# A change to a kernel

A Trainium2 kernel in raw Bass. Each change is traced through the code before it is run; then its result is given, and at the end why.

## The inputs

From the reference program:

~~~python
D_MODEL = 1024
BATCH = 1
SEQ = 256
DEPTH = 2
N_META = 16
N_A_LAYERS = DEPTH // 2
N_B_LAYERS = DEPTH - N_A_LAYERS
POOL_WINDOWS = (2, 4, 8, 16)
POOL_GROUP = D_MODEL // len(POOL_WINDOWS)
SB_HEADS = 16
SB_HEAD_DIM = D_MODEL // SB_HEADS
Q_BLOCK = 128
PEER_HEADS = 8
PEER_N_KEYS = 128
PEER_N_EXPERTS = PEER_N_KEYS * PEER_N_KEYS
PEER_TOPK = 16
PEER_QUERY_DIM = 256
PEER_HALF = PEER_QUERY_DIM // 2
PEER_CHUNK = 16
EPS = 1e-6
DEPTH_2 = 1
MEM_LEN = 256
MOBA_HEADS = 8
MOBA_HEAD_DIM = 64
MOBA_BLOCK = 256
MOBA_TOPK = 3
MOBA_Q_CHUNK = 32
RET_HEADS = 4
RET_QK_DIM = 128
RET_V_DIM = 128
RET_CHUNK = 128
ROPE_BASE = 10000.0
MEM_HEADS = 4
MEM_HEAD_DIM = 128
REL_BUCKETS = 32
REL_MAX_DIST = 2048
D_FF = 2816
CONV_WIDTH = 3
NEG_INF = -1e30
MOBA_W = MOBA_HEADS * MOBA_HEAD_DIM
RET_QK_W = RET_HEADS * RET_QK_DIM
RET_V_W = RET_HEADS * RET_V_DIM
MEM_W = MEM_HEADS * MEM_HEAD_DIM
IN_SPLIT_AT = tuple(int(s) for s in np.cumsum(IN_SIZES)[:-1])
D_IN = int(sum(IN_SIZES))
def setup_inputs(seed=0):
    out = dict(first_inputs(seed))
    for name, value in second_inputs(seed + 1).items():
        if name != "x":
            out[name + "_2"] = value
    return out
def setup_inputs(seed=0):
    import zlib
    import numpy as np
    out = dict(_drawn_inputs(seed))
    spreads = {}
    factors = {'kv_norm': 2.816,
     'k_norm': 5.648,
     'q_norm': 5.212,
     'g_mix_2': 4.879,
     'ret_gn_gain_2': 8.0,
     'g_mem_2': 8.0,
     'g_ffn_2': 14.77,
     'conv_b_2': 15.024,
     'g_final_2': 8.096,
     'rel_bias_2': 3.389}
    for name, (base, spread) in spreads.items():
        noise = np.random.default_rng([zlib.crc32(name.encode()), seed]).standard_normal(out[name].shape)
        drawn = base * np.exp(spread * noise) if base else spread * noise
        out[name] = jnp.asarray(drawn.astype(out[name].dtype))
    for name, factor in factors.items():
        out[name] = (out[name] * factor).astype(out[name].dtype)
    return out
~~~

## The kernel

This version passes the check below. Parts that the changes do not touch are left out, as marked.

~~~python
from contextlib import ExitStack
import numpy as np
import concourse.bass as bass
from concourse import mybir
D = 1024
SEQ = 256
META = 16
LTOK = SEQ + META
DC = D // 128
EPS = 1e-6
NEG = -1e30
EXPERTS = 128 * 128
# ... lines 13 to 16 left out
RET_DK = 128
# ... lines 18 to 68 left out
for _name, _n in [("mix0", 8), ("mix1", 8), ("kvn", 8), ("gmix", 8), ("gmem", 8), ("gffn", 8),
                  ("knorm", 1), ("qnorm", 1), ("convb", 44), ("convw", 132)]:
    COL[_name] = _at
    _at += _n
NCOL = _at
CST = {}
_at = 0
for _name, _n in [("ident", 128), ("tri", 128), ("ones", 128), ("iota", 16), ("sel", 16), ("valid", 384)]:
    CST[_name] = _at
    _at += _n
# ... lines 79 to 85 stand in the diff
NCS2 = _at
def program(nc, xin, metain, units, cols, cst, cs2, poolm, bc_rows, peer_u, peer_v, mem, rel, out):
    fp32 = mybir.dt.float32
    bf16 = mybir.dt.bfloat16
# ... lines 90 to 96 left out
    with ctx:
# ... lines 98 to 100 left out
        def S(name):
            if name not in sems:
                sems[name] = ctx.enter_context(nc.semaphore(name))
            return sems[name]
# ... lines 105 to 124 left out
        with ExitStack() as shared:
            r0 = shared.enter_context(nc.sbuf_tensor("ring_r", [128, R * 1024], fp32r))
            r1 = shared.enter_context(nc.sbuf_tensor("a1_r", [128, A1W], fp32r))
            r2 = shared.enter_context(nc.sbuf_tensor("a2_r", [128, A2W], fp32r))
            r3 = shared.enter_context(nc.sbuf_tensor("late_r", [128, 4096], fp32r))
        wring = sb("wring", [128, R, 1024])
        a1 = sb("a1", [128, A1W])
# ... lines 132 to 134 left out
        late = sb("late", [128, 4096])
        free2 = [0]
        def take2(n, at=None):
# ... lines 138 to 152 left out
        SMALL = free2[0]
# ... lines 154 to 196 left out
        keys0 = late[:, 0:2048]
        kept = late[:, :].rearrange("p (n d) -> p n d", d=1024)
        early = sb("early", [128, 896])
        tsb = sb("tsb", [128, 32])
        bcG = late[:, 2688:3200]
        oh2 = late[:, 3200:3712]
        def cs2_(name, a=0, n=128):
            at = CS2[name] + a
# ... lines 205 to 215 stand in the diff
        free2[0] = SMALL
        xH, xL = [r2[:, o:o + 2048].rearrange("p (c t) -> p c t", t=SEQ) for o in (SMALL, SMALL + 2048)]
        take2(4096)
        w_hi = [r2[:, SMALL + 4096 + i * 1024:SMALL + 5120 + i * 1024] for i in range(WH)]
# ... lines 220 to 222 left out
        pw = take2(2048).rearrange("p (b n) -> p b n", b=2)
        spare = take2(1024)
        mrg = [a2[:, 0:1024], spare]
        memx = pw
        up_cv = a2[:, pw_at:pw_at + 1024].rearrange("p (b k t) -> p b k t", b=2, k=2)
        aT = a2[:, pw_at + 1024:pw_at + 1536].rearrange("p (b t) -> p b t", b=2)
        kmT = h[:, 2, :].rearrange("p (j t) -> p j t", t=SEQ)
        vmem = hn[:, 2, :].rearrange("p (t d) -> p t d", t=2)
        keys1 = [h[:, 2, :], hn[:, 2, :]]
        xflat = xT[:, :, :].rearrange("p c t -> p (c t)")
        zs = [[xflat[:, 0:1024], xflat[:, 1024:2048]], [a1[:, 4096 - 1024:4096], a1[:, 11264:12288]],
              [hn[:, 0, :], hn[:, 1, :]]]
        bcL = bcF[:, :]
        ps = ctx.enter_context(nc.psum_tensor("ps", [128, 8, 512], fp32))
# ... lines 237 to 285 left out
        IN_T = [8, 9, 10, 11, 12, 13, 14, 15, 0, 1, 2, 3, 4, 5, 6, 7, 16, 17, 18, 19]
# ... lines 287 to 295 left out
            return 16 + SLOTS <= n < 16 + 3 * SLOTS and (n - 16) % SLOTS < ACT_FROM and (n - 16) % SLOTS % 3 == 0
        pe_slots, dve_slots, act_slots = [0], [0], [0]
        for n in range(16 + 4 * SLOTS):
            pe_slots.append(pe_slots[-1] + (not on_dve(n)))
# ... lines 300 to 305 stand in the diff
            return slice(a * 512, (a + 1) * 512)
        block = ctx.enter_context(nc.Block())
        @block.sync
        def _(sp):
            for t, (c0, P) in enumerate(TILES[:2]):
                sp.dma_start(h[:, t, :], xin[c0:c0 + P, :]).then_inc(S("ld_h"), 16)
            sp.dma_start(h[0:META, 2, :], metain).then_inc(S("ld_h"), 16)
            sp.dma_start(poolP.rearrange("p g s t -> p (g s t)"), poolm).then_inc(S("ld_p"), 16)
            sp.dma_start(cstc[:, :], cst).then_inc(S("ld_c"), 16)
            sp.dma_start(colc[:, :], cols).then_inc(S("ld_c"), 16)
            for n in range(N_RING):
                if n == 2:
                    sp.dma_start(bcP, bc_rows[2:3, :].to_broadcast([128, D])).then_inc(S("ld_s"), 16)
                    sp.dma_start(bcF[:, :], bc_rows[0:1, :].to_broadcast([128, D])).then_inc(S("ld_f"), 16)
                    for m in range(2):
                        sp.dma_start(keys0[:, m * 1024:(m + 1) * 1024], units[KEYS0 + m, :, :]).then_inc(S("ld_k"), 16)
                if n == U0["wqA"]:
                    sp.dma_start(early[:, 0:128], cs2[:, CS2["flip"]:CS2["flip"] + 128]).then_inc(S("ld_e"), 16)
                    sp.dma_start(early[:, 128:896], cs2[:, CS2["bucket"]:NCS2]).then_inc(S("ld_e"), 16)
# ... lines 325 to 331 stand in the diff
                    sp.dma_start(bcL, bc_rows[4:5, :].to_broadcast([128, D])).then_inc(S("ld_s"), 16)
                if n == U0["oA"]:
                    sp.wait_ge(S("turned"), AT["kvA"][3] + 2)
                    for m in range(2):
                        sp.dma_start(keys1[m], units[KEYS1 + m, :, :]).then_inc(S("ld_k"), 16)
                if n == U0["mem_k"]:
                    sp.wait_ge(S("eidx"), tk_number(1, 1, 4))
                    sp.dma_start(memx[:, :, :], mem.rearrange("(t p) d -> p t d", p=128)).then_inc(S("ld_mem"), 16)
                if n in early_at:
                    sp.dma_start(early_at[n], units[in_dram[n], :, :]).then_inc(loaded(n)[0], 16)
                    continue
                if n in KEPT:
                    if n < U0["wqB"]:
                        sp.wait_ge(S("sc0_pe"), PEER_H + 1)
                        sp.dma_start(weights(n)[:, 0, :], units[in_dram[n], :, :]).then_inc(S("kept"), 16)
                    continue
                i = ring_no[n]
                if i >= R:
                    sp.wait_ge(S("w_used"), ring_units[i - R] + 1)
                sp.dma_start(wring[:, i % R, :], units[in_dram[n], :, :]).then_inc(S(f"w{i % R}"), 16)
            for t in range(2):
                for a in range(2):
                    sp.wait_ge(S("fin"), 2 * t + a + 1)
                    sp.dma_start(out[t * 128:(t + 1) * 128, half(a)], hn[:, t, half(a)]).then_inc(S("stored"), 16)
            sp.wait_ge(S("stored"), 64)
# ... lines 357 to 401 left out
        def _(pe):
            owed = {}
            def claim(*banks):
                for b in banks:
                    if b in owed:
                        pe.wait_ge(*owed.pop(b))
            def owe(sem, val, *banks):
                for b in banks:
                    owed[b] = (S(sem), val)
# ... lines 411 to 474 left out
            pe.wait_ge(S("pw"), 2)
# ... lines 476 to 604 left out
            def front(i, bg):
# ... lines 606 to 666 left out
                tokens_out(lambda c, c0, P: xTq[:, c, :], [i], DC, "q_raw", first=i,
                           between=lambda c: at("q", c, DC, "qe"))
# ... lines 669 to 681 left out
                tokens_out(lambda c, c0, P: oT[:, c, 0:P], [i], DC, "wo_h", first=i,
                           between=lambda c: at("o", c, DC, "oe"))
# ... lines 684 to 691 left out
            def stick(i, tick):
# ... lines 693 to 705 left out
                def after(p):
                    n = 8 * i + p
                    sp_ = t_of(p, nk * 256).rearrange("p (r k n) -> p r k n", r=2, k=nk)
                    pe.wait_ge(S("sp"), n + 1)
# ... lines 710 to 718 left out
                def values(p):
                    n = 8 * i + p
                    w_ = z_of(p, nk * 256).rearrange("p (r k n) -> p r k n", r=2, k=nk)
# ... lines 722 to 754 left out
            def by_parts(dst, x, w, start, stop):
                for m, (a, b) in enumerate([(x[0], w[0]), (x[0], w[1]), (x[1], w[0])]):
                    last = nc.tensor.matmul(dst, a, b, start=start and m == 0, stop=stop and m == 2)
                return last
            def split_cols_unit(b, xs, second=None):
                wh, wl = split_unit()
                claim(b)
                for c in range(DC):
                    if c == 4 and second:
                        pe.wait_ge(S("x_low"), second)
                    e = slice(c * 128, (c + 1) * 128)
# ... lines 766 to 779 stand in the diff
                if c == 0:
                    claim(b0, b0 + 1, b0 + 2, b0 + 3)
                wh, wl = split_unit()
                for t in range(2):
                    for j in range(2):
                        e = slice(j * 512, (j + 1) * 512)
                        last = by_parts(ps[:, b0 + 2 * t + j, :], [x[:, t * 128:(t + 1) * 128] for x in lhs(c)],
# ... lines 787 to 790 left out
            def split_tokens_apart(lhs, cs, chunks, b0, ready=None):
                parts = []
                if cs[0] == 0:
                    claim(b0, b0 + 1, b0 + 2, b0 + 3)
                for t in range(2):
                    if ready:
                        pe.wait_ge(S("x_low"), ready + t)
                    for i, c in enumerate(cs):
# ... lines 799 to 801 left out
                        for j in range(2):
                            e = slice(j * 512, (j + 1) * 512)
                            last = by_parts(ps[:, b0 + 2 * t + j, :], [x[:, t * 128:(t + 1) * 128] for x in lhs(c)],
# ... lines 805 to 809 left out
            def turn(src, t, b0, chunks, sem):
# ... lines 811 to 847 left out
                last = nc.tensor.matmul(ps[:, j, :], cs2_("flip"),
                                        pw.rearrange("p b n -> p (b n)")[:, j * 512:(j + 1) * 512],
                                        start=True, stop=True)
# ... lines 851 to 856 left out
            def ahead(i, t):
                n, u, b0 = SPLIT0 + i, i % 4, (0, 4)[i // 4]
# ... lines 859 to 863 left out
                if u == 0:
                    claim(b0 + t)
                for c in range(2):
                    e = slice(c * 512, (c + 1) * 512)
                    last = by_parts(ps[:, b0 + t, :], [x[:, 2 * u + c, t * 128:t * 128 + 128] for x in (xH, xL)],
# ... lines 869 to 877 left out
            for i in range(AHEAD):
                if i == 2:
                    pe.wait_ge(S("x_low"), X_PARTS["n2B"] + 2)
# ... lines 881 to 899 stand in the diff
                claim(b)
                nc.tensor.matmul(ps[:, b, 0:256], qkT[:, 12 + hd, 0:128], qkT[:, 8 + hd, :], start=True, stop=True)
                nc.tensor.matmul(ps[:, b, 256:384], qkT[:, 12 + hd, 128:256], qkT[:, 8 + hd, 128:256],
                                 start=True, stop=True).then_inc(S("rs_pe"), 1)
                owe("rs_sb", hd + 1, b)
            def ret_values():
                pe.wait_ge(S("vr_ev"), 2)
                pe.wait_ge(S("rs_sb"), 4)
                claim(6, 7)
                for hd in range(4):
                    e = slice(hd * 128, hd * 128 + 128)
                    sT = mrg[hd // 2][:, (hd % 2) * 384:(hd % 2) * 384 + 384]
                    nc.tensor.matmul(ps[:, 6, e], sT[:, 0:128], vtok[:, 1, 0, e], start=True, stop=True)
                    nc.tensor.matmul(ps[:, 7, e], sT[:, 128:256], vtok[:, 1, 0, e], start=True, stop=False)
                    nc.tensor.matmul(ps[:, 7, e], sT[:, 256:384], vtok[:, 1, 1, e], start=False, stop=True)\
                        .then_inc(S("ry_pe"), 1)
                owe("ry_ps", 1, 6, 7)
            def soft_s(n):
                b = n % 2
                claim(b)
                if n < 8:
                    c, r = n // 2, slice(64 * (n % 2), 64 * (n % 2) + 64)
                    nc.tensor.matmul(ps[:, b, 0:128], qkT[r, c, 0:128], qkT[r, 4 + c, 0:128], start=True, stop=True)
                    nc.tensor.matmul(ps[:, b, 128:384], qkT[r, c, 128:256], qkT[r, 4 + c, :], start=True, stop=True)\
                        .then_inc(S("ss_pe"), 1)
                else:
                    for t in range(2):
                        last = nc.tensor.matmul(ps[:, b, t * 256:(t + 1) * 256],
                                                qkT[:, 16 + n - 8, t * 128:(t + 1) * 128], kmT[:, n - 8, :],
                                                start=True, stop=True)
# ... lines 930 to 936 stand in the diff
                if n < 8:
                    order = [(0, 0), (1, 128), (2, 256)]
                else:
                    order = [(0, 0), (2, 128), (1, 256), (3, 384)]
                for src, dst in order:
                    last = nc.tensor.transpose(ps[:, b, dst:dst + 128], p_[:, src * 128:(src + 1) * 128], ident)
# ... lines 943 to 973 stand in the diff
                    ret_values()
                if j == 18:
                    soft_s(0)
            for n in range(12):
# ... lines 978 to 990 stand in the diff
            soft_o(11)
            for k, after in enumerate([("y_low", 8), ("yr_low", 2), ("y_low", 12)]):
                pe.wait_ge(S(after[0]), after[1])
# ... lines 994 to 1003 left out
            merged = lambda c: (xH[:, c, :], xL[:, c, :])
# ... lines 1005 to 1015 left out
            for j in range(2 * FFC):
                split_cols_unit(j % 6, (xH, xL), X_PARTS["n3"] + 4 if j == 0 else None)
# ... lines 1018 to 1025 left out
        def _(act):
# ... lines 1027 to 1038 left out
            def t_out(tag, tiles, dst, scale=1.0, tb=6):
                for n, t in enumerate(tiles):
                    c0, P = TILES[t]
                    act.wait_ge(S("turned"), AT[tag][3] + n + 1)
                    nc.scalar.activation(dst(c0, P), ps2(tb).rearrange("p (c n) -> p c n", n=128)[:, :, 0:P],
                                         ACT.Copy, scale=scale).then_inc(S("turned_out"), 1)
            def tokens_ev(units_done, tiles, dst, sem, func=ACT.Copy, b0=0):
                act.wait_ge(S("w_used"), units_done)
                for n, t in enumerate(tiles):
                    nc.scalar.activation(dst(t), ps2(b0 + 2 * n, TILES[t][1]), func).then_inc(S(sem), 1)
# ... lines 1049 to 1063 left out
            def coef(t, k, n):
                c, p = slice(k % 8, k % 8 + 1), pe_slots[n]
                act.wait_ge(S("gelu"), n + 1)
                nc.scalar.activation(cga[:, c], gel[:, c], ACT.Copy, scale=gates[t][:, k:k + 1]).then_inc(S("cga"), 1)
# ... lines 1068 to 1071 left out
                nc.scalar.activation(diag[:, p % ND, 0:W], unit_mat, ACT.Copy, scale=cga[:, c]).then_inc(S("diag_a"), 1)
# ... lines 1073 to 1081 left out
            def x_row(t):
                nc.scalar.activation(ps2(4), hT(t), ACT.Copy).then_inc(S("x_row"), 1)
            def y_out(t, m):
                act.wait_ge(S("y_pe"), m)
                nc.scalar.activation(hh(t), ps2(META_BANK if t == 2 else 6, TILES[t][1]), ACT.Copy).then_inc(S("y"), 1)
# ... lines 1087 to 1100 left out
            def scores_out(hd, tiles):
                e = slice(256 * hd, 256 * hd + 256)
                for t in tiles:
                    if t == 2:
                        nc.scalar.activation(s_meta[0:META, e], ps[0:META, 3, 0:256], ACT.Copy).then_inc(S("scM"), 1)
# ... lines 1106 to 1156 left out
            def front(i, bg):
# ... lines 1158 to 1163 left out
                def rstd_64(sums, ln, n, done):
                    act.preload_act_table_set("natural_log_exp_and_others")
                    nc.scalar.activation(sums, sums, ACT.Ln, bias=eps[:, :], scale=1.0 / 64).then_inc(S(ln), 1)
                    act.wait_ge(S(ln), n)
                    nc.scalar.activation(sums, sums, ACT.Exp, scale=-0.5).then_inc(S(done), 1)
# ... lines 1169 to 1194 left out
                for n, t in enumerate(kvt):
                    P, k0 = TILES[t][1], (256 if t == 2 else 128 * t)
                    act.wait_ge(S("kt_pe"), 2 * i + n + 1)
                    nc.scalar.activation(kT[:, :, k0:k0 + P], ps2((2, 0)[n]).rearrange("p (c n) -> p c n", n=128)[:, :, 0:P],
                                         ACT.Copy, scale=gcol("knorm")).then_inc(S("k_norm"), 1)
# ... lines 1200 to 1210 left out
                def query_raw(b):
                    act.wait_ge(S("w_used"), U0["wq" + X] + 4 * b + 4)
                    nc.scalar.activation(s_sb1[:, 512 * b:512 * b + 512], ps[:, b, :], ACT.Copy).then_inc(S("q1_raw"), 1)
# ... lines 1214 to 1235 left out
            def stick(i, tick):
# ... lines 1237 to 1244 left out
                def weights(p):
                    n = 8 * i + p
                    w_ = z_of(p, nk * 256)
                    act.wait_ge(S("dd"), n + 1)
                    nc.scalar.activation(w_, w_, ACT.Exp).then_inc(S("w"), 1)
                def out_(p):
                    n = 8 * i + p
                    act.wait_ge(S("o_pe"), n + 1)
                    nc.scalar.activation(oT[:, p, :], ps[:, 3, 384:512], ACT.Copy).then_inc(S("o_ev"), 1)
# ... lines 1254 to 1271 left out
            def w_high(n):
                if SPLIT0 <= n < N_RING:
# ... lines 1274 to 1276 left out
                    nc.scalar.activation(high(n), weights(n)[:, 0, :], ACT.Copy).then_inc(S("w_high"), 1)
            def x_high(tag, t, c0=0, c1=DC, done=1):
                act.wait_ge(S("turned_out"), AT[tag][3] + done)
                nc.scalar.activation(xH[:, c0:c1, t * 128:(t + 1) * 128],
                                     xT[:, c0:c1, t * 128:(t + 1) * 128], ACT.Copy).then_inc(S("x_high"), 1)
# ... lines 1282 to 1295 left out
            for j in range(4):
                bg.to(SIDE["mem_k"] + 3 * (j + 1))
                act.wait_ge(S("w_used"), U0["mem_k"] + j + 1)
                nc.scalar.activation(kmT[:, j, :], ps[:, j % 2, 0:256], ACT.Copy).then_inc(S("km_ev"), 1)
            bg.to(SIDE["trev"])
            act.wait_ge(S("w_used"), U0["mem_v"] + 4)
            for t in range(2):
                nc.scalar.activation(vmem[:, t, :], ps[:, 2 + t, :], ACT.Copy).then_inc(S("vm_ev"), 1)
            bg.to(SIDE["n2"])
            act.wait_ge(S("trev_sb"), 1)
            act.dma_start(trev_d, pw[0:8, 0, 0:384]).then_inc(S("trev_d"), 16)
# ... lines 1307 to 1314 left out
            bg.to(SIDE["flip"] + 3)
            act.wait_ge(S("flip_pe"), 1)
            nc.scalar.activation(biasT.rearrange("p h y -> p (h y)"), ps[:, 0:4, :].rearrange("p b n -> p (b n)"),
                                 ACT.Copy).then_inc(S("bias"), 1)
# ... lines 1319 to 1330 left out
            def in_v(k, name, b0, sem, func=ACT.Copy):
                act.wait_ge(S("w_used"), U0[name] + 4)
                for t in range(2):
                    nc.scalar.activation(vtok[:, k, t, :], ps[:, b0 + t, :], func).then_inc(S(sem), 1)
# ... lines 1335 to 1340 left out
                w_high(SPLIT0 + i)
            in_v(0, "va", 6, "va_ev")
            n0 = U0["qr"]
# ... lines 1344 to 1350 stand in the diff
                act.wait_ge(S("nmx"), n + 1)
                if n >= 2:
                    act.wait_ge(S("pt_pe"), n - 1)
                if n < 8:
                    spans, src, scale = [(0, 128), (128, 384)], p_, 1.0
                else:
                    spans, src, scale = [(0, 256), (256, 512)], ps[:, n % 2, :], RET_DK ** -0.5
                for t, (a, b) in enumerate(spans):
                    col = 8 * (n % 2) + t
# ... lines 1360 to 1371 stand in the diff
                    c, r = n // 2, slice(64 * (n % 2), 64 * (n % 2) + 64)
                    dst = yH[r, 0, c, :]
# ... lines 1374 to 1380 stand in the diff
                w_high(n0 + 2 * n + 2)
                if n == 0:
                    act.wait_ge(S("var_ready"), AT["ry"][1] + 1)
                    nc.scalar.activation(tsb[:, 16:24], tsb[:, 16:24], ACT.Ln).then_inc(S("k_ln"), 1)
                    act.wait_ge(S("k_ln"), 3)
                    nc.scalar.activation(tsb[:, 16:24], tsb[:, 16:24], ACT.Exp, scale=-0.5).then_inc(S("std_ready"), 1)
# ... lines 1387 to 1390 left out
                if n:
                    soft_oev(n - 1)
                if n in YR_AT:
# ... lines 1394 to 1406 stand in the diff
            for k in range(3):
                for c in range(4):
                    w_high(n0 + 4 * k + c + 2)
                    if c < 2:
                        act.wait_ge(S("z_ev"), 4 * k + 4)
                        nc.scalar.activation(zs[k][c], zs[k][c], ACT.Sigmoid).then_inc(S("z_sig"), 1)
            for t in range(2):
                act.wait_ge(S("mg_pe"), t + 1)
                nc.scalar.activation(xH[:, :, t * 128:(t + 1) * 128],
                                     ps2(4 + 2 * t).rearrange("p (c n) -> p c n", n=128), ACT.Copy)\
# ... lines 1417 to 1422 left out
            for t in range(2):
                for a in range(2):
                    act.wait_ge(S("out_h"), 2 * t + a + 1)
                    square_half(h[:, t, half(a)], t, a, 17 + t)
# ... lines 1427 to 1433 left out
            def a_high(j):
                act.wait_ge(S("a_T"), j + 1)
                nc.scalar.activation(aH[:, j, :], aT[:, j % 2, :], ACT.Copy).then_inc(S("a_high"), 1)
            n0 = U0["up"]
            for j in range(FFC):
                for k in range(2):
# ... lines 1440 to 1444 left out
                    nc.scalar.activation(up_cv[:, j % 2, k, :], ps[:, (2 * j + k) % 6, 0:256], ACT.Identity,
                                         scale=gcol("convw", 88 + m), bias=gcol("convb", m)).then_inc(S("cv0"), 1)
# ... lines 1447 to 1460 left out
        def _(dve):
# ... lines 1462 to 1471 left out
            def rstd(tag, src, dst, n_wait, width):
                if n_wait:
                    dve.wait_ge(S("squared"), AT[tag][0] + n_wait)
                v.tensor_scalar(dst, src, 1.0 / width, EPS, ALU.mult, ALU.add).then_inc(S("var_ready"), 1)
# ... lines 1476 to 1509 left out
            for u in range(2):
                dve.wait_ge(*loaded(u))
                w4 = weights(u)[:, 0, :].rearrange("p (g c d) -> p g c d", g=2, c=2)
                v.tensor_tensor(w4, w4, bcP[:, 512 * u:512 * u + 512].rearrange("p (g d) -> p g d", g=2)
                                .unsqueeze(2).to_broadcast([128, 2, 2, 256]), ALU.mult).then_inc(S("pw"), 1)
# ... lines 1515 to 1740 left out
            def stick(i, tick):
# ... lines 1742 to 1754 left out
                def softplus(p):
# ... lines 1756 to 1758 left out
                    v.scalar_tensor_tensor(t_, z_, 0.0, t_, ALU.max, ALU.add).then_inc(S("sp"), 1)
# ... lines 1760 to 1783 left out
            def w_low(n):
                if SPLIT0 <= n < N_RING:
                    dve.wait_ge(S("w_high"), n - SPLIT0 + 1)
                    v.tensor_tensor(low(n), weights(n)[:, 0, :], high(n), ALU.subtract).then_inc(S("w_low"), 1)
            def x_low(t):
                e = slice(t * 128, (t + 1) * 128)
                dve.wait_ge(S("x_high"), 1)
                v.tensor_tensor(xL[:, :, e], xT[:, :, e], xH[:, :, e], ALU.subtract).then_inc(S("x_low"), 1)
# ... lines 1792 to 1819 left out
            def scaled_halves(t, col):
                for a in range(2):
                    v.tensor_scalar(hn[:, t, half(a)], h[:, t, half(a)], rs[:, col:col + 1], None, ALU.mult)\
# ... lines 1823 to 1828 left out
            def x_low_half(tag, t, a, done):
                e = slice(t * 128, (t + 1) * 128)
                dve.wait_ge(S("x_high"), X_PARTS[tag] + done)
                v.tensor_tensor(xL[:, 4 * a:4 * a + 4, e], xT[:, 4 * a:4 * a + 4, e], xH[:, 4 * a:4 * a + 4, e],
                                ALU.subtract).then_inc(S("x_low"), 1)
            dve.wait_ge(S("vsum"), pe_slots[16 + 4 * SLOTS])
            v.tensor_copy(h[:, 1, half(1)], ps[:, 7, :]).then_inc(S("y"), 1)
            dve.wait_ge(S("squared"), AT["n2B"][0] + 1)
            v.tensor_copy(h[:, 1, half(0)], ps[:, 6, :]).then_inc(S("y"), 1)
# ... lines 1838 to 1845 left out
            def c2(name, a=0, n=256):
                return cs2_(name, a, n)
            def rotate(j):
# ... lines 1849 to 1856 stand in the diff
                dve.wait_ge(S("rs_pe"), hd + 1)
                v.tensor_tensor(mrg[hd // 2][:, (hd % 2) * 384:(hd % 2) * 384 + 384], ps[:, 4 + hd % 2, 0:384],
                                c2("decay", 384 * hd, 384), ALU.mult).then_inc(S("rs_sb"), 1)
            y3 = hn[:, 0, :].rearrange("p (g e) -> p g e", e=128)
# ... lines 1861 to 1866 left out
            for t in range(2):
                dve.wait_ge(S("sg"), t + 1)
                v.tensor_tensor(vtok[:, 2, t, :], ps[:, 4 + t, :], vtok[:, 2, t, :], ALU.mult).then_inc(S("gr_ev"), 1)
# ... lines 1870 to 1875 stand in the diff
                    rotate(j - 3)
                if 12 <= j < 16:
                    decayed(j - 12)
# ... lines 1879 to 1886 left out
            def soft_l(n):
                p_ = pw[:, n % 2, :]
# ... lines 1889 to 1906 left out
            def soft_n(n):
                p_ = pw[:, n % 2, :]
# ... lines 1909 to 1919 left out
            def soft_y(n):
                dve.wait_ge(S("y_high"), n + 1)
                if n < 8:
                    c, r = n // 2, slice(64 * (n % 2), 64 * (n % 2) + 64)
                    hi, lo = yH[r, 0, c, :], yL[r, c, :]
# ... lines 1925 to 1931 stand in the diff
            link(v.tensor_reduce(var, q3, AX, ALU.add))
            v.tensor_scalar(var, var, 1.0 / 128, EPS, ALU.mult, ALU.add).then_inc(S("var_ready"), 1)
            for n in range(12):
                w_low(n0 + 2 * n + 2)
                soft_n(n)
                if n - 1 in YR_AT:
# ... lines 1938 to 1944 stand in the diff
                w_low(n0 + 2 * n + 3)
                if n:
                    soft_y(n - 1)
# ... lines 1948 to 1952 left out
                if n == 2:
                    dve.wait_ge(S("gr_ev"), 2)
                    for t in range(2):
                        v.tensor_tensor(y4[:, t, :], y4[:, t, :], vtok[:, 2, t, :], ALU.mult).then_inc(S("x_ready"), 1)
            soft_y(11)
            n0 = U0["br"]
            for k in range(3):
                for c in range(4 if k < 2 else 2):
                    w_low(n0 + 4 * k + c + 2)
                for t in range(2):
# ... lines 1963 to 1971 left out
                    if k == 0:
                        v.tensor_tensor(mrg[t], P2, zs[k][t], ALU.mult).then_inc(S("br0_ps"), 1)
                    else:
                        v.tensor_tensor(zs[k][t], P2, zs[k][t], ALU.mult).then_inc(S(f"br{k}_ps"), 1)
# ... lines 1976 to 1983 left out
            for t in range(2):
                e = slice(t * 128, (t + 1) * 128)
                dve.wait_ge(S("x_high"), X_PARTS["mg"] + 1 + t)
                v.tensor_tensor(xL[:, :, e], ps2(4 + 2 * t).rearrange("p (c n) -> p c n", n=128), xH[:, :, e],
                                ALU.subtract).then_inc(S("x_low"), 1)
# ... lines 1989 to 1992 left out
            def add_t(n, sem, t, units_done, b0):
# ... lines 1994 to 2058 left out
def _n(w):
# ... lines 2060 to 2062 left out
def _pack_units(a):
# ... lines 2064 to 2066 left out
    up = np.stack([_t(w_up[:, :DFF]), _t(w_up[:, DFF:])], axis=1).reshape(-1, 128, 1024)
    keys = [a["peer_keys"][l].reshape(2, 8, 128, 128).transpose(0, 3, 1, 2).reshape(2, 128, 1024) for l in range(2)]
    kv, wq = a["w_kv"], a["peer_wq"]
    front = [_n(kv[:, :D]), _n(kv[:, D:]), _n(a["w_q"][0]), _n(a["w_o"][0]), _t(wq[1]), keys[1]]
    parts = [
        a["pool_w"][0].reshape(2, 2, 2, 128, 256).transpose(0, 3, 1, 2, 4).reshape(2, 128, 1024),
# ... lines 2073 to 2076 left out
        _n(a["w_br_attn_2"][0]), _n(a["w_br_ret_2"][0]), _n(a["w_br_mem_2"][0]), _n(a["w_out_2"][0]), up,
        _n(a["w_down_2"][0])]
    return np.ascontiguousarray(np.concatenate(parts, axis=0))
def _cols(v):
    return v.reshape(-1, 128).T
def _pack_cols(a):
    two = lambda g: np.concatenate([g, g]).reshape(128, 1)
    cw = a["conv_w_2"][0]
    return np.ascontiguousarray(np.concatenate(
        [_cols(a["norm_mix"][0]), _cols(a["norm_mix"][1]), _cols(a["kv_norm"]), _cols(a["g_mix_2"][0]),
         _cols(a["g_mem_2"][0]), _cols(a["g_ffn_2"][0]), two(a["k_norm"]), two(a["q_norm"][0]),
         _cols(a["conv_b_2"][0]), _cols(cw[0]), _cols(cw[1]), _cols(cw[2])], axis=1))
def _constants():
    f = np.float32
    i = np.arange(128)
    valid = np.zeros((128, 384), f)
    future = np.where(i[:, None] < i[None, :], 0.0, NEG)
    valid[:, 128:256] = future
    valid[META:, 256:384] = NEG
    c1 = [np.eye(128), (i[:, None] >= i[None, :]), np.ones((128, 128)), np.tile(np.arange(16), (128, 1)),
# ... lines 2097 to 2103 stand in the diff
    sin = np.concatenate([-np.sin(ang), np.sin(ang)]).astype(f)
    scale = f(RET_DK ** -0.5)
    decay = np.zeros((128, 4, 384))
    for hd in range(4):
        lg = np.log1p(-2.0 ** (-5.0 - hd))
        for a, (j0, i0, n) in {0: (0, 0, 256), 256: (128, 128, 128)}.items():
            diff = (i0 + np.arange(n))[None, :] - (j0 + i)[:, None]
            decay[:, hd, a:a + n] = np.where(diff >= 0, np.exp(lg * np.maximum(diff, 0)), 0.0)
    dist = 255 - np.arange(384)
    d = np.maximum(dist, 1).astype(f)
    large = 16 + (np.log(d / f(16)) / f(np.log(2048 / 16)) * f(16)).astype(np.int32)
    bucket = np.where(dist < 16, np.maximum(dist, 0), np.minimum(large, 31))
    hot = np.zeros((128, 384))
    hot[bucket, np.arange(384)] = 1.0
# ... lines 2118 to 2124 stand in the diff
        for t in range(LTOK):
            lo = max(0, t - w + 1)
            pool[g, lo:t + 1, t] = 1.0 / min(t + 1, w)
            pool[g, t, t] -= 1.0
    pool = pool[:, order][:, :, order]
    poolm = np.zeros((128, 4, 3, LTOK), f)
    for s, (c0, P) in enumerate(TILES):
        poolm[0:P, :, s, :] = pool[:, c0:c0 + P, :].transpose(1, 0, 2)
    return cst, cs2, poolm.reshape(128, -1)
def kernel(**inputs):
    import concourse.bacc as bacc
    from concourse.bass_utils import run_bass_kernel_spmd
    a = {k: np.asarray(v) for k, v in inputs.items()}
    cst, cs2, poolm = _constants()
    bc = np.zeros((5, D), np.float32)
    bc[0], bc[1], bc[2] = a["norm_ffn"][0], a["norm_ffn"][1], a["pool_scale"][0]
    bc[3, 0:512], bc[4] = a["ret_gn_gain_2"][0], a["g_final_2"]
    arrays = {
        "xin": a["x"][0], "metain": a["meta_tokens"], "units": _pack_units(a), "cols": _pack_cols(a),
        "cst": cst, "cs2": cs2, "poolm": poolm, "bc_rows": bc,
        "peer_u": a["peer_u"].reshape(2 * EXPERTS, D), "peer_v": a["peer_v"].reshape(2 * EXPERTS, D),
        "mem": a["mem_2"][0], "rel": a["rel_bias_2"]}
    arrays = {k: np.ascontiguousarray(v) for k, v in arrays.items()}
# ... lines 2148 to 2150 left out
    args.append(nc.dram_tensor("result", (SEQ, D), mybir.dt.float32, kind="ExternalOutput").ap())
# ... lines 2152 to 2154 left out
~~~

## The check

Each version is built for the chip and then run in the instruction-level simulator with its race detector on. The run must end, and the outputs must be finite and agree with the reference within bounds. A version can fail by a data race, a semaphore race, a deadlock, NaN or inf, wrong values, a read of memory that it has not written, or a refusal by the build. The simulator fills memory that was never written with NaN and refuses most reads of bytes that still belong to an earlier tile.

## Change 1, to the kernel above

~~~diff
--- before.py
+++ after.py
@@ -79,7 +79,7 @@
 NCST = _at
 CS2 = {}
 _at = 0
-for _name, _n in [("swap", 128), ("flip", 128), ("cosq", 256), ("sinq", 256), ("cosk", 256), ("sink", 256),
+for _name, _n in [("flip", 128), ("cosq", 256), ("sinq", 256), ("cosk", 256), ("sink", 256),
                   ("decay", 4 * 384), ("bucket", 384), ("future", 384)]:
     CS2[_name] = _at
     _at += _n
@@ -205,11 +205,11 @@
             if name in ("flip", "bucket", "future"):
                 at -= CS2["flip"] if name == "flip" else CS2["bucket"] - 128
                 return early[:, at:at + n]
-            at -= 0 if name == "swap" else 128
             return late[:, at:at + n]
         qkT = a1[:, 0:5120].rearrange("p (j t) -> p j t", t=SEQ)
         yL = r1[:, 0:5120].rearrange("p (j t) -> p j t", t=SEQ)
         vtok = a1[:, 5120:8192].rearrange("p (k t d) -> p k t d", k=3, t=2)
+        turned_sides = a1[:, 12288:13312].rearrange("p (n t) -> p n t", t=SEQ)
         yH = r1[:, 8192:11264].rearrange("p (k c t) -> p k c t", k=3, c=4)
         aH, aL = [r1[:, o:o + FFC * SEQ].rearrange("p (j t) -> p j t", t=SEQ) for o in (0, FFC * SEQ)]
         WH = 3
@@ -300,6 +300,8 @@
             dve_slots.append(dve_slots[-1] + on_dve(n))
             act_slots.append(act_slots[-1] + on_act(n))
         META_BANK = 2
+        Z_BANKS = [(3, 5), (6, 7)]
+        YR_BANKS = (6, 7)
         X_PARTS = {"n2A": 0, "n2B": 1, "mg": 3, "n3": 5}
         COL2 = {14: 21, 17: 22, 18: 23, 19: 24, 20: 25}
         def half(a):
@@ -325,7 +327,6 @@
                     sp.dma_start(tsb[0:32, 0:8], rel).then_inc(S("ld_e"), 16)
                 if n == SPLIT0 + R + AHEAD:
                     sp.wait_ge(S("w_used"), SPLIT0 + AHEAD)
-                    sp.dma_start(late[:, 0:128], cs2[:, 0:128]).then_inc(S("ld_m"), 16)
                     sp.dma_start(late[:, 128:2688], cs2[:, CS2["cosq"]:CS2["bucket"]]).then_inc(S("ld_m"), 16)
                     sp.dma_start(bcG, bc_rows[3:4, 0:512].to_broadcast([128, 512])).then_inc(S("ld_m"), 16)
                 if n == U0["in_z"]:
@@ -766,14 +767,16 @@
                     last = by_parts(ps[:, b, 0:SEQ], (wh[:, e], wl[:, e]), [x[:, c, :] for x in xs],
                                     c == 0, c == DC - 1)
                 used(last)
-            def split_halves_unit(u, b0):
+            def split_halves_unit(u, banks, between=None):
                 if u == 0:
-                    claim(b0, b0 + 1)
+                    claim(*banks)
                 wh, wl = split_unit()
                 for c in range(2):
                     e = slice(c * 512, (c + 1) * 512)
+                    if c and between:
+                        between()
                     for t in range(2):
-                        last = by_parts(ps[:, b0 + t, :], [x[:, 2 * u + c, t * 128:t * 128 + 128] for x in (xH, xL)],
+                        last = by_parts(ps[:, banks[t], :], [x[:, 2 * u + c, t * 128:t * 128 + 128] for x in (xH, xL)],
                                         (wh[:, e], wl[:, e]), u + c == 0, u + c == 4)
                 used(last)
             def split_tokens_unit(lhs, c, chunks, b0):
@@ -881,19 +884,11 @@
                 used(ahead(i, 1))
             owe("vr_ev", 2, 0, 1)
             for u in range(2, 4):
-                split_halves_unit(u, 4)
+                split_halves_unit(u, (4, 5))
             owe("gr_ev", 2, 4, 5)
             for u in range(4):
-                split_halves_unit(u, 6)
+                split_halves_unit(u, (6, 7))
             owe("va_ev", 2, 6, 7)
-            def swap(j):
-                b = 4 + j % 2
-                pe.wait_ge(S("iT_ev"), j + 1)
-                pe.wait_ge(S("ld_m"), 48)
-                claim(b)
-                nc.tensor.matmul(ps[:, b, 0:256], cs2_("swap"), qkT[:, 8 + j, :], start=True, stop=True)\
-                    .then_inc(S("sw_pe"), 1)
-                owe("rot_ps", j + 1, b)
             def ret_scores(hd):
                 b = 4 + hd % 2
                 pe.wait_ge(S("rot"), 4 + hd + 1)
@@ -930,7 +925,7 @@
                     last.then_inc(S("ss_pe"), 1)
                 owe("ss_ps", n + 1, b)
             def soft_t(n):
-                b = 2 + n % 2
+                b = 2
                 p_ = pw[:, n % 2, :]
                 pe.wait_ge(S("pn"), n + 1)
                 claim(b)
@@ -943,31 +938,28 @@
                 last.then_inc(S("pt_pe"), 1)
                 owe("pt_ev", n + 1, b)
             def soft_o(n):
-                b = 4 + n % 2
                 pT_ = pw[:, n % 2, 512:1024]
                 pe.wait_ge(S("pt_ev"), n + 1)
-                claim(b)
+                claim(4)
                 if n < 8:
                     r = slice(64 * (n % 2), 64 * (n % 2) + 64)
                     v = slice(n * 64, n * 64 + 64)
-                    nc.tensor.matmul(ps[r, b, 0:256], vtok[:, 0, 0, v], pT_[:, 0:256], start=True, stop=False)
-                    nc.tensor.matmul(ps[r, b, 128:256], vtok[:, 0, 1, v], pT_[:, 256:384], start=False, stop=True)\
+                    nc.tensor.matmul(ps[r, 4, 0:256], vtok[:, 0, 0, v], pT_[:, 0:256], start=True, stop=False)
+                    nc.tensor.matmul(ps[r, 4, 128:256], vtok[:, 0, 1, v], pT_[:, 256:384], start=False, stop=True)\
                         .then_inc(S("so_pe"), 1)
                 else:
                     v = slice((n - 8) * 128, (n - 8) * 128 + 128)
-                    nc.tensor.matmul(ps[:, b, 0:256], vmem[:, 0, v], pT_[:, 0:256], start=True, stop=False)
-                    nc.tensor.matmul(ps[:, b, 0:256], vmem[:, 1, v], pT_[:, 256:512], start=False, stop=True)\
+                    nc.tensor.matmul(ps[:, 4, 0:256], vmem[:, 0, v], pT_[:, 0:256], start=True, stop=False)
+                    nc.tensor.matmul(ps[:, 4, 0:256], vmem[:, 1, v], pT_[:, 256:512], start=False, stop=True)\
                         .then_inc(S("so_pe"), 1)
-                owe("y_low", n + 1, b)
-            def z_unit(u):
-                split_halves_unit(u % 4, 6)
+                owe("y_low", n + 1, 4)
+            def z_unit(u, between=None):
+                split_halves_unit(u % 4, Z_BANKS[u // 4 % 2], between)
                 if u % 4 == 3:
-                    owe("z_ev", 2 * (u // 4) + 2, 6, 7)
+                    owe("z_ev", 2 * (u // 4) + 2, *Z_BANKS[u // 4 % 2])
             for j in range(20):
                 split_cols_unit(j % 4, (xH, xL))
                 owe("iT_ev", j + 1, j % 4)
-                if 2 <= j < 10:
-                    swap(j - 2)
                 if 11 <= j < 15:
                     ret_scores(j - 11)
                 if j == 17:
@@ -978,13 +970,16 @@
                 if n < 11:
                     soft_s(n + 1)
                 z_unit(2 * n)
-                soft_t(n)
-                z_unit(2 * n + 1)
+                if n < 11:
+                    z_unit(2 * n + 1)
+                    soft_t(n)
+                else:
+                    z_unit(2 * n + 1, lambda: soft_t(n))
                 if n:
                     soft_o(n - 1)
                 if n in YR_AT:
                     t = YR_AT.index(n)
-                    b = 2 + (n + 1) % 2
+                    b = YR_BANKS[t]
                     pe.wait_ge(S("x_ready"), AT["yr"][2] + t + 1)
                     turn(hn[:, 0, half(t)], t, b, 4, "yr_pe")
                     owe("yr_low", t + 1, b)
@@ -1344,7 +1339,13 @@
             for j in range(20):
                 w_high(n0 + j + 2)
                 act.wait_ge(S("w_used"), n0 + j + 1)
-                nc.scalar.activation(qkT[:, IN_T[j], :], ps[:, j % 4, 0:256], ACT.Copy).then_inc(S("iT_ev"), 1)
+                i = nc.scalar.activation(qkT[:, IN_T[j], :], ps[:, j % 4, 0:256], ACT.Copy)
+                if j < 8:
+                    if j >= 4:
+                        act.wait_ge(S("rot_in"), j - 3)
+                    nc.scalar.activation(turned_sides[0:64, j % 4, :], ps[64:128, j % 4, 0:256], ACT.Copy)
+                    i = nc.scalar.activation(turned_sides[64:128, j % 4, :], ps[0:64, j % 4, 0:256], ACT.Copy)
+                i.then_inc(S("iT_ev"), 1)
             act.preload_act_table_set("natural_log_exp_and_others")
             def soft_e(n):
                 p_ = pw[:, n % 2, :]
@@ -1360,12 +1361,11 @@
                     nc.scalar.activation(p_[:, a:b], src[:, a:b], ACT.Exp, bias=nmx[:, col:col + 1], scale=scale,
                                          accum_out=nmx[:, col + 2:col + 3]).then_inc(S("pe_"), 1)
             def soft_tev(n):
-                b = 2 + n % 2
                 w_ = 384 if n < 8 else 512
                 act.wait_ge(S("pt_pe"), n + 1)
                 if n >= 2:
                     act.wait_ge(S("so_pe"), n - 1)
-                nc.scalar.activation(pw[:, n % 2, 512:512 + w_], ps[:, b, 0:w_], ACT.Copy).then_inc(S("pt_ev"), 1)
+                nc.scalar.activation(pw[:, n % 2, 512:512 + w_], ps[:, 2, 0:w_], ACT.Copy).then_inc(S("pt_ev"), 1)
             def soft_oev(n):
                 act.wait_ge(S("so_pe"), n + 1)
                 if n < 8:
@@ -1374,7 +1374,7 @@
                 else:
                     r = slice(0, 128)
                     dst = yH[:, 2, n - 8, :]
-                nc.scalar.activation(dst, ps[r, 4 + n % 2, 0:256], ACT.Copy).then_inc(S("y_high"), 1)
+                nc.scalar.activation(dst, ps[r, 4, 0:256], ACT.Copy).then_inc(S("y_high"), 1)
             n0 = U0["in_z"]
             soft_e(0)
             for n in range(12):
@@ -1394,13 +1394,14 @@
                     t = YR_AT.index(n)
                     act.wait_ge(S("yr_pe"), t + 1)
                     nc.scalar.activation(yH[:, 1, :, t * 128:(t + 1) * 128],
-                                         ps[:, 2 + (n + 1) % 2, :].rearrange("p (c n) -> p c n", n=128), ACT.Copy)\
+                                         ps[:, YR_BANKS[t], :].rearrange("p (c n) -> p c n", n=128), ACT.Copy)\
                         .then_inc(S("yr_high"), 1)
                 if n % 2:
                     m = n // 2
                     act.wait_ge(S("w_used"), n0 + 4 * m + 4)
                     for t in range(2):
-                        nc.scalar.activation(zs[m // 2][t][:, (m % 2) * 512:(m % 2 + 1) * 512], ps[:, 6 + t, :], ACT.Copy)\
+                        nc.scalar.activation(zs[m // 2][t][:, (m % 2) * 512:(m % 2 + 1) * 512],
+                                             ps[:, Z_BANKS[m % 2][t], :], ACT.Copy)\
                             .then_inc(S("z_ev"), 1)
             soft_oev(11)
             n0 = U0["br"]
@@ -1849,8 +1850,8 @@
                 x_ = qkT[:, 8 + j, :]
                 k_ = "q" if j < 4 else "k"
                 tmp = oh2[:, (j % 2) * 256:(j % 2) * 256 + 256]
-                dve.wait_ge(S("sw_pe"), j + 1)
-                v.tensor_tensor(tmp, ps[:, 4 + j % 2, 0:256], c2("sin" + k_), ALU.mult).then_inc(S("rot_ps"), 1)
+                dve.wait_ge(S("iT_ev"), j + 1)
+                v.tensor_tensor(tmp, turned_sides[:, j % 4, :], c2("sin" + k_), ALU.mult).then_inc(S("rot_in"), 1)
                 link(v.tensor_tensor(x_, x_, c2("cos" + k_), ALU.mult))
                 v.tensor_tensor(x_, x_, tmp, ALU.add).then_inc(S("rot"), 1)
             def decayed(hd):
@@ -1870,6 +1871,7 @@
             for i in (10, 11, 12, 13):
                 w_low(SPLIT0 + i)
             n0 = U0["qr"]
+            dve.wait_ge(S("ld_m"), 32)
             for j in range(20):
                 w_low(n0 + j + 2)
                 if 3 <= j < 11:
@@ -1925,7 +1927,7 @@
                 else:
                     r = slice(0, 128)
                     hi, lo = yH[:, 2, n - 8, :], yL[:, 16 + n - 8, :]
-                v.tensor_tensor(lo, ps[r, 4 + n % 2, 0:256], hi, ALU.subtract).then_inc(S("y_low"), 1)
+                v.tensor_tensor(lo, ps[r, 4, 0:256], hi, ALU.subtract).then_inc(S("y_low"), 1)
             n0 = U0["in_z"]
             soft_l(0)
             link(v.tensor_tensor(q3, y3, y3, ALU.mult))
@@ -1938,7 +1940,7 @@
                     t = YR_AT.index(n - 1)
                     dve.wait_ge(S("yr_high"), t + 1)
                     v.tensor_tensor(yL[:, 8:12, t * 128:(t + 1) * 128],
-                                    ps[:, 2 + n % 2, :].rearrange("p (c n) -> p c n", n=128),
+                                    ps[:, YR_BANKS[t], :].rearrange("p (c n) -> p c n", n=128),
                                     yH[:, 1, :, t * 128:(t + 1) * 128], ALU.subtract).then_inc(S("yr_low"), 1)
                 if n < 11:
                     soft_l(n + 1)
@@ -2097,7 +2099,6 @@
           (i[:, None] % META == np.arange(META)[None, :]), valid]
     cst = np.concatenate([np.asarray(x, f) for x in c1], axis=1)
     half = RET_DK // 2
-    swap = np.roll(np.eye(128), half, axis=1)
     inv = f(10000.0) ** (-np.arange(half, dtype=f) / f(half))
     ang = (np.arange(SEQ, dtype=f)[None, :] * inv[:, None]).astype(f)
     cos = np.concatenate([np.cos(ang), np.cos(ang)]).astype(f)
@@ -2118,7 +2119,7 @@
     fut = np.zeros((128, 384))
     fut[:, dist < 0] = NEG
     cs2 = np.concatenate([np.asarray(x, f) for x in
-                          [swap, np.eye(128)[::-1], cos, sin, cos * scale, sin * scale, decay.reshape(128, -1), hot, fut]], axis=1)
+                          [np.eye(128)[::-1], cos, sin, cos * scale, sin * scale, decay.reshape(128, -1), hot, fut]], axis=1)
     order = np.concatenate([np.arange(META, LTOK), np.arange(META)])
     pool = np.zeros((4, LTOK, LTOK))
     for g, w in enumerate((2, 4, 8, 16)):
~~~

### Trace

1. Hunks in order.
   - The `CS2` table loses `swap` (128 columns).
   - `cs2_` loses its shift; `turned_sides = a1[:, 12288:13312]` is new (four slots of 256).
   - `Z_BANKS` and `YR_BANKS` are new.
   - SP drops one of three `ld_m` DMAs.
   - `split_halves_unit` takes banks and a `between`.
   - `swap(j)` goes, with `sw_pe` and `rot_ps`.
   - `soft_t` keeps to bank 2 and `soft_o` to bank 4. z groups alternate (3,5) and (6,7).
   - `soft_t(n)` moves behind `z_unit(2n+1)`; for n=11 it sits inside that unit.
   - The retention turn uses banks 6 and 7.
   - ACT writes two crossed halves for j<8 and waits `rot_in`.
   - ACT and DVE readers follow the new banks. DVE waits `ld_m` 32.
   - The host arrays lose `swap`.

2. Constants. Now flip=0, cosq=128, sinq=384, cosk=640, sink=896, decay=1152, bucket=2688, future=3072, NCS2=3456. The DMA `late[:, 128:2688]` from `cs2[:, CS2["cosq"]:CS2["bucket"]]` is 2560 columns on both sides. `cs2_("cosq")` gives `late[:,128:]` and decay gives 1152, the same column as in the array. `flip` subtracts 0 and lands at early 0; `bucket` subtracts 2560 and lands at 128. The host concatenation drops the same first entry, so layout and data agree.

3. `ld_m`. Two DMAs remain, total 32. The old wait for 48 stood in `swap`, which is removed. The DVE readers of sin, cos, decay and bcG come after `dve.wait_ge(S("ld_m"), 32)`, which is the full total, so no partial count can meet it. Could the earlier wait hang? `w_low(SPLIT0+13)` precedes it, with n0 = SPLIT0+12, so PE can run through units below n0+2. SP waits only for `w_used` SPLIT0+AHEAD. The printed units (u from 2 to 3 left, then four) make AHEAD 6, so SP is released well before. A ring slot needed earlier by SP frees at a unit no later than that. No cycle.

4. The crossed copy. `swap` was `np.roll(np.eye(128), 64, axis=1)`, hence out[i] = x[(i+64)%128]. ACT now writes `turned_sides[0:64]` from `ps[64:128]` and the other half likewise: the same permutation, with `sin` already signed. `IN_T[j]` = 8+j for j<8, which matches `rotate`'s `qkT[:, 8+j]`. ScalarE may read PSUM and write SBUF. Each operand has one start partition and dim 0 steps one row; starts 0 and 64 are quadrant-aligned. The Trainium skill does not say that input and output must start alike.

5. Is `iT_ev` on only the third copy enough? The Trainium skill's PSUM page gives ScalarE's queue as strict FIFO, so the two copies ahead, on the same engine, are processed first. DVE waits `iT_ev` j+1 before reading both `turned_sides` and `qkT`; PE's bank is owed `iT_ev` j+1, after all three reads.

6. Slot reuse. At j=4 ACT waits `rot_in` 1, given by the `tmp` product of rotate(0), which read slot 0. At j=7 it waits 4, from rotate(3). DVE runs rotate(j-4) in its iteration j-1, which needs `w_high(n0+j+1)`, issued in ACT iteration j-1, and `iT_ev` j-3. Both precede the ACT wait, so nothing is circular. `tmp` is still ahead of the linked multiply on DVE, whose wait also covers it in order.

7. Does `a1` reach column 13312, and is the region free? `A1W` is in left-out lines. Printed neighbours end at 12288 (`zs[1][1]`), and aH/aL at 11264. No printed line shows another tenant at this time; this remains an unseen dependency.

8. Banks 4 and 5 after `swap`. `owed` holds `gr_ev` 2, so `ret_scores(0)` and `(1)` wait on that; (2) and (3) wait on `rs_sb` 1 and 2. `rot` 5 to 8 still comes from DVE iterations 7 to 10.

9. First trips of the soft loop. n=0: `z_unit(0)` claims 3 (`iT_ev` 20) and 5 (`rs_sb` 4). `soft_t(0)` claims 2 (`iT_ev` 19). n=1: `soft_o(0)` claims 4 (`rs_sb` 3). n=2: `z_unit(4)` claims 6 and 7 (`ry_ps` 1). Each last reader is covered.

10. One bank for `soft_t`. `soft_t(n)` needs `pt_ev` n from ACT iteration n-1, whose needs are `pt_pe` n and `so_pe` n-2: all PE iteration n-1 or older. One bank for `soft_o`: `soft_o(n-1)` needs `y_low` n-1, from `soft_y(n-2)` in DVE iteration n-1, after `y_high` n-1, after `so_pe` n-1. All these precede PE iteration n's `soft_o`. `soft_o(11)` needs `y_low` 11, similarly from iteration 11.

11. The move of `soft_t`. `z_unit(2n+1)` needs `w_low(n0+2n+1)`, made by DVE in iteration n-1 by `w_low(n0 + 2 * n + 3)`. So it does not depend on `pt_pe` n+1. ACT's `w_high(n0+2n+2)` needs at most unit n0+2n-1 with WH=3. For n=11, `between` waits `pn` 12; DVE's `w_low(n0+24)` ahead of it needs unit n0+21. The transposes go to bank 2 while the open sums lie in 6 and 7, so their cleared bits are elsewhere.

12. z groups. Group m takes n=2m and 2m+1. ACT uses `Z_BANKS[m % 2]`, PE `Z_BANKS[u // 4 % 2]`: equal. Group 2 claims `z_ev` 2 on 3 and 5; the reader is ACT iteration 1. The last group (6,7) is owed 12, as ACT counts it.

13. The turn into 6 and 7. `YR_AT` is in left-out lines. `x_ready` comes in DVE iteration 2, which puts the turn late. With n=4 and 5, group 1 is closed, `z_ev` 4 comes from ACT iteration 3, and group 2 is in 3 and 5. Then `z_unit(12)` at n=6 claims `yr_low` 1 and 2. The second comes from DVE iteration 6, after `w_low(n0+14)` (needs unit n0+11, PE iteration 5) and `soft_n(6)` (its `soft_e` needs nothing of PE iteration 6's z units). It clears.

14. With n=3 the matter would differ: ACT waits `yr_pe` before its `z_ev` 4, while PE would await `z_ev` 4 for bank 6. With n=6 or 7 the turn would meet an open group. The printed lines do not settle the tuple. The DVE and ACT readers use the same `YR_BANKS[t]`, t being `YR_AT.index`.

15. Later claims on 0 to 7 find `pt_ev` 12 on 2, `z_ev` 10 on 3 and 5, `y_low` 12 on 4, `z_ev` 12 on 6 and 7; all are reached without the branch units.

16. Weighing. No printed line leads to a failure. The riskiest new access is DVE's read of `turned_sides`, closed by `dve.wait_ge(S("iT_ev"), j + 1)` and its reuse by `act.wait_ge(S("rot_in"), j - 3)`. What stays open is `A1W` and `YR_AT`; a bad `YR_AT` would most likely be a deadlock. The forecast is a pass.

Verdict before the run: it passes the check (chance of passing: 77 in 100).

### Result

The version passed the check.

## Why change 1 passed

A near version failed with a data race:

~~~text
PsumBankConflict: PSUM bank conflict (core 0): Activation READ(ps) and the earlier PE WRITE(ps) both use PSUM bank 4, partitions 0-31, and nothing orders them: the earlier instruction is PE instruction #3033 and engine Activation is only synchronized with PE instructions through #3031.
Prior Instruction I-9455 :  PE Matmult out=[dt.float32@ps_set+2304:[[4096, 128], [1, 256]]] in=[dt.float32@a2_set+12560:[[13840, 128], [1, 256]], dt.float32@hn_set+2944:[[3072, 128], [1, 128]]] start_tensor_calc=False stop_tensor_calc=True tile_size=(128, 128) tile_position=(0, 0)  update:S[so_pe]++1
[cut]
~~~

From that version to this one:

~~~diff
--- before.py
+++ after.py
@@ -939,21 +939,17 @@
                 owe("pt_ev", n + 1, b)
             def soft_o(n):
-                o = 256 * (n % 2)
                 pT_ = pw[:, n % 2, 512:1024]
                 pe.wait_ge(S("pt_ev"), n + 1)
-                if n == 0:
-                    claim(4)
-                if n >= 2:
-                    pe.wait_ge(S("y_low"), n - 1)
+                claim(4)
                 if n < 8:
                     r = slice(64 * (n % 2), 64 * (n % 2) + 64)
                     v = slice(n * 64, n * 64 + 64)
-                    nc.tensor.matmul(ps[r, 4, o:o + 256], vtok[:, 0, 0, v], pT_[:, 0:256], start=True, stop=False)
-                    nc.tensor.matmul(ps[r, 4, o + 128:o + 256], vtok[:, 0, 1, v], pT_[:, 256:384], start=False, stop=True)\
+                    nc.tensor.matmul(ps[r, 4, 0:256], vtok[:, 0, 0, v], pT_[:, 0:256], start=True, stop=False)
+                    nc.tensor.matmul(ps[r, 4, 128:256], vtok[:, 0, 1, v], pT_[:, 256:384], start=False, stop=True)\
                         .then_inc(S("so_pe"), 1)
                 else:
                     v = slice((n - 8) * 128, (n - 8) * 128 + 128)
-                    nc.tensor.matmul(ps[:, 4, o:o + 256], vmem[:, 0, v], pT_[:, 0:256], start=True, stop=False)
-                    nc.tensor.matmul(ps[:, 4, o:o + 256], vmem[:, 1, v], pT_[:, 256:512], start=False, stop=True)\
+                    nc.tensor.matmul(ps[:, 4, 0:256], vmem[:, 0, v], pT_[:, 0:256], start=True, stop=False)
+                    nc.tensor.matmul(ps[:, 4, 0:256], vmem[:, 1, v], pT_[:, 256:512], start=False, stop=True)\
                         .then_inc(S("so_pe"), 1)
                 owe("y_low", n + 1, 4)
@@ -1379,5 +1375,5 @@
                     r = slice(0, 128)
                     dst = yH[:, 2, n - 8, :]
-                nc.scalar.activation(dst, ps[r, 4, 256 * (n % 2):256 * (n % 2) + 256], ACT.Copy).then_inc(S("y_high"), 1)
+                nc.scalar.activation(dst, ps[r, 4, 0:256], ACT.Copy).then_inc(S("y_high"), 1)
             n0 = U0["in_z"]
             soft_e(0)
@@ -1932,5 +1928,5 @@
                     r = slice(0, 128)
                     hi, lo = yH[:, 2, n - 8, :], yL[:, 16 + n - 8, :]
-                v.tensor_tensor(lo, ps[r, 4, 256 * (n % 2):256 * (n % 2) + 256], hi, ALU.subtract).then_inc(S("y_low"), 1)
+                v.tensor_tensor(lo, ps[r, 4, 0:256], hi, ALU.subtract).then_inc(S("y_low"), 1)
             n0 = U0["in_z"]
             soft_l(0)
~~~

`soft_o` now puts every result in bank 4, so the easiest break is PE starting one head while ACT or DVE still reads the previous one. `claim(4)` prevents it: the call before left `owe("y_low", n + 1, 4)`, so `soft_o(11)` waits `y_low` 11. That comes from `soft_y(10)`, which itself waited `y_high` 11, so both readers of head 10 are done.

The near version split bank 4 into halves (`o = 256 * (n % 2)`) and waited only `pe.wait_ge(S("y_low"), n - 1)`: the reader of head n-2. The message's write starts at 2304 = 4*512 + 256, and its `hn_set+2944` is 2048 + 512 + 384, the `vmem[:, 1, v]` of n = 11. That `soft_o(11)` had waited `y_low` 10. The ACT read is likely `soft_oev(10)`, which waits `so_pe` 11 and reads columns 0 to 255. Different columns, same bank, nothing between.

The deciding rule is on the PSUM skill page and agrees with the message: two engines on one bank × 32-partition quadrant collide whatever the addresses, so guard by bank. A chip run of either version is not run.

The single bank cannot deadlock: `soft_y(n-2)` runs in DVE iteration n-1, and all that it waits for comes from PE work queued before `soft_o(n-1)` in iteration n.

The trace in hindsight. The forecast was right. Step 10 decided it, with step 9 for the first trip: bank 4 is reclaimed only after `y_low` of the head before, and that wait closes no cycle.

Step 14 is false in part: "With n=6 or 7 the turn would meet an open group". At n=7 `z_unit(15)` has already closed group 3, so the turn would wait `z_ev` 8, while ACT's iteration 7 waits `yr_pe` before giving it. Of the two, only n=6 meets an open group.

Step 7 rested on the unprinted `A1W` and steps 13 and 14 on the unprinted `YR_AT`; step 3's ring-slot sentence rested on unprinted ring numbers. The pass settles these for the simulator. The remaining counts hold on recount.

To carry over. When results that alternated between two PSUM banks are packed into one, check that PE's wait before each write covers the last reader of the whole bank, not just of the columns being rewritten, and that this tighter wait is met by work queued ahead of it.
